# A change to a kernel

A Trainium2 kernel in Tile. Each change is traced through the code before it is run; then its result is given, and at the end why.

## The inputs

From the reference program:

~~~python
D_MODEL = 1024
BATCH = 1
SEQ = 256
DEPTH = 2
PLE_DIM = 256
D_FF = 2816
RMS_EPS = 1e-6
N_NORMS = 8
LRU_HEADS = 6
LRU_HEAD_DIM = 64
LRU_WIDTH = LRU_HEADS * LRU_HEAD_DIM
CONV_WIDTH = 4
LRU_C = 8.0
MLSTM_HEADS = 4
MLSTM_HEAD_DIM = 64
MLSTM_WIDTH = MLSTM_HEADS * MLSTM_HEAD_DIM
MLSTM_CHUNK = 64
RWKV_HEADS = 6
RWKV_HEAD_DIM = 64
RWKV_WIDTH = RWKV_HEADS * RWKV_HEAD_DIM
DECAY_LORA = 64
ICLR_LORA = 64
GATE_LORA = 128
GN_EPS = 64e-5
D_MIX = LRU_WIDTH + MLSTM_WIDTH + RWKV_WIDTH
RWKV_SPLITS = (RWKV_WIDTH, RWKV_WIDTH, RWKV_WIDTH, DECAY_LORA, ICLR_LORA, GATE_LORA)
N_RWKV_COLS = 3 * RWKV_WIDTH + DECAY_LORA + ICLR_LORA + GATE_LORA
MIXER_SPLITS = (LRU_WIDTH, LRU_WIDTH,
                MLSTM_WIDTH, MLSTM_WIDTH, MLSTM_WIDTH, MLSTM_WIDTH, MLSTM_HEADS, MLSTM_HEADS,
                N_RWKV_COLS)
N_IN = 2 * LRU_WIDTH + 4 * MLSTM_WIDTH + 2 * MLSTM_HEADS + N_RWKV_COLS
kernel_name = "hymba_style_lru_mlstm_rwkv7_trunk"
~~~

The reference program's inputs, by name, type and shape:

~~~text
x: float32 [1, 256, 1024]
p: float32 [2, 1, 256, 256]
norm_g: float32 [2, 8, 1024]
ffn_w_in: float32 [2, 2, 1024, 5632]
ffn_w_out: float32 [2, 2, 2816, 1024]
w_in: float32 [2, 1024, 3208]
w_out: float32 [2, 1024, 1024]
lru_conv_w: float32 [2, 4, 384]
lru_conv_b: float32 [2, 384]
lru_w_a: float32 [2, 6, 64, 64]
lru_b_a: float32 [2, 384]
lru_w_x: float32 [2, 6, 64, 64]
lru_b_x: float32 [2, 384]
lru_lambda: float32 [2, 384]
m_b_i: float32 [2, 4]
m_b_f: float32 [2, 4]
m_norm: float32 [2, 256]
rw_mu: float32 [2, 1408]
rw_w0: float32 [2, 384]
rw_w_up: float32 [2, 64, 384]
rw_a0: float32 [2, 384]
rw_a_up: float32 [2, 64, 384]
rw_g_up: float32 [2, 128, 384]
rw_k_k: float32 [2, 384]
rw_k_a: float32 [2, 384]
rw_r_k: float32 [2, 6, 64]
rw_ln_w: float32 [2, 384]
rw_ln_b: float32 [2, 384]
ple_w_proj: float32 [2, 256, 1024]
ple_w_gate: float32 [2, 1024, 1024]
~~~

## The kernel

This version passes the check below. Parts that the changes do not touch are left out, as marked.

~~~python
from contextlib import ExitStack
import concourse.bass as bass
import concourse.tile as tile
from concourse import mybir
from concourse._compat import with_exitstack
F32 = mybir.dt.float32
F32R = mybir.dt.float32r
I32 = mybir.dt.int32
BF16 = mybir.dt.bfloat16
AF = mybir.ActivationFunctionType
ALU = mybir.AluOpType
AX = mybir.AxisListType
NOSYNC = mybir.DependencyInfo(mybir.DependencyClass.NoSync, mybir.DependencyReason.DATA)
L = 2
D = 1024
T = 256
FF = 2816
NG = FF // 256
KF = FF // 128
CW = 1024
NB = 6
ST = 3
SKEW = 3
UNITS = [0, 1, 2, 3, 4, 5, 6, 7, 8, 9, 21, 11, 12, 13, 14, 15, 16, 17, 18, 19, 20, 10]
DEC = 0.6065306597126334
EPS = 1e-6
GN_EPS = 64e-5
GELU_C = 0.7978845608028654
C_G, C_CW, C_CB, C_BA, C_BX, C_LAM = 0, 32, 44, 47, 50, 53
C_MU, C_W0, C_A0, C_KK, C_KA, C_RK, C_BI, C_BF = 56, 67, 70, 73, 76, 79, 82, 83
NP = 84
@with_exitstack
def trunk(ctx: ExitStack, tc: tile.TileContext, a: dict, out: bass.AP):
    nc = tc.nc
    pe, act, dve, pool = nc.tensor, nc.scalar, nc.vector, nc.gpsimd
    mul, add, sub, amax, amin = ALU.mult, ALU.add, ALU.subtract, ALU.max, ALU.min
    def mk(name, bufs=1, **kw):
        return ctx.enter_context(tc.tile_pool(name=name, bufs=bufs, **kw))
    const = mk("const")
    par = mk("par")
    xp = mk("xp")
    wp = mk("wp")
    tp = mk("tp")
    psp = mk("psp", 8, space=bass.MemoryType.PSUM)
    def acc_ps(i=0):
        return psp.tile([128, 512], F32, name="ac", tag=f"ac{i}", bufs=2)
    def ps():
        return psp.tile([128, 512], F32, name="bk", tag="bk", bufs=4)
    def mm(o, lhsT, rhs, start=True, stop=True):
        return pe.matmul(o, lhsT=lhsT, rhs=rhs, start=start, stop=stop)
    def cload(name, shape, src=None):
        t = const.tile(shape, F32, name=name)
        nc.sync.dma_start(out=t, in_=a[name] if src is None else src)
        return t
    ctx.enter_context(tc.manual_schedule())
    x = [xp.tile([128, D], F32, name=f"x{m}") for m in range(2)]
# ... lines 57 to 67 left out
    bsel = cst[:, 898:900]
    nhalf = cst[:, 900:916]
    sel4 = const.tile([4, 512], F32, name="sel4")
    ones4 = const.tile([4, 256], F32, name="ones4")
    def powm(dst, src, n):
        pool.tensor_tensor(out=dst, in0=src, in1=nhalf[:, :n], op=ALU.pow)
    seq = []
    for l in range(L):
        def ffn_w(f):
            r = [a["w1b"][l, f, c] for c in range(4)]
            r += [a["w1a"][l, f, i, s] for i in range(KF - 2) for s in range(2)]
            return r + [a["w2"][l, f, h, c] for h in range(2) for c in range(KF // 2)]
# ... lines 80 to 88 left out
        st, ready = [], []
    def pump(n=1):
        while n > 0 and W.split < len(seq) and W.split - W.freed < NB:
            while W.dma < min(len(seq), W.split + ST):
                t = wp.tile([128, CW], F32, name="st", tag="st", bufs=ST)
                nc.sync.dma_start(out=t, in_=seq[W.dma])
                W.st.append(t)
                W.dma += 1
            t = W.st.pop(0)
            hi = wp.tile([128, CW], F32R, name="hi", tag="hi", bufs=NB)
            act.activation(hi, t, AF.Copy)
            lo = wp.tile([128, CW], F32R, name="lo", tag="lo", bufs=NB)
            dve.tensor_tensor(out=lo, in0=t, in1=hi.bitcast(F32), op=sub)
            W.ready.append((hi, lo))
            W.split += 1
            n -= 1
    def take():
        if not W.ready:
            pump(1)
        W.taken += 1
        return W.ready.pop(0)
    def free(n=1):
        W.freed += n
    def params(l):
        P = {}
        prm = prm_all[l]
        P["prm"] = prm
        d = par.tile([128, 40], F32, name="drv", tag="drv", bufs=2)
        P["omu"] = d[:, 0:11]
        pool.tensor_scalar(out=d[:, 0:11], in0=prm[:, C_MU:C_MU + 11], scalar1=-1.0, scalar2=1.0, op0=mul, op1=add)
        for j, (k, c) in enumerate((("hba", C_BA), ("hbx", C_BX), ("hw0", C_W0), ("ha0", C_A0), ("hka", C_KA))):
            P[k] = d[:, 11 + 3 * j:14 + 3 * j]
            pool.tensor_scalar(out=P[k], in0=prm[:, c:c + 3], scalar1=0.5, scalar2=None, op0=mul)
        P["oka"] = d[:, 26:29]
        pool.tensor_scalar(out=P["oka"], in0=prm[:, C_KA:C_KA + 3], scalar1=-0.5, scalar2=1.0, op0=mul, op1=add)
        P["rks"] = d[:, 32:38].rearrange("p (a b) -> p a b", a=3)
        for p in range(3):
            pool.tensor_scalar(out=P["rks"][:, p, :], in0=bsel, scalar1=prm[:, C_RK + p:C_RK + p + 1], scalar2=None, op0=mul)
        lam = prm[:, C_LAM:C_LAM + 3]
        w = par.tile([128, 24], F32, name="spw", tag="spw", bufs=2)
        nl, ab, e, u, r, ln, cr = (w[:, 3 * i:3 * i + 3] for i in range(7))
        dve.tensor_scalar(out=nl, in0=lam, scalar1=-1.0, scalar2=None, op0=mul)
        dve.tensor_tensor(out=ab, in0=lam, in1=nl, op=amin)
        act.activation(e, ab, AF.Exp)
        log1p(u, r, ln, cr, e)
        P["nl4"] = d[:, 29:32]
        dve.scalar_tensor_tensor(out=ln, in0=nl, scalar=0.0, in1=ln, op0=amax, op1=add)
        dve.tensor_scalar(out=P["nl4"], in0=ln, scalar1=-4.0, scalar2=None, op0=mul)
        return P
    def param_loads(l, P):
        for n, sh in (("wau", [128, 384]), ("gup", [128, 384]), ("lw", [128, 2, 3, 128])):
            P[n] = par.tile(sh, F32, name=n, tag=n, bufs=1)
            nc.sync.dma_start(out=P[n], in_=a[n][l])
        P["row"] = par.tile([128, 1024], F32, name="row", tag="row", bufs=1)
        nc.sync.dma_start(out=P["row"], in_=a["row"][l].partition_broadcast(128))
    def log1p(u, r, ln, cr, e):
        dve.tensor_scalar(out=u, in0=e, scalar1=1.0, scalar2=None, op0=add)
        act.activation(ln, u, AF.Ln)
        dve.reciprocal(out=r, in_=u)
        dve.scalar_tensor_tensor(out=cr, in0=u, scalar=-1.0, in1=e, op0=add, op1=sub)
        dve.tensor_tensor(out=cr, in0=cr, in1=r, op=mul)
        dve.tensor_tensor(out=ln, in0=ln, in1=cr, op=sub)
    def gain_row(l, n):
        g = par.tile([128, D], F32, name="pg", tag="pg", bufs=1)
        nc.sync.dma_start(out=g, in_=a["ng"][l, n].partition_broadcast(128))
        return g
    def stats(m):
        st = tp.tile([128, 8], F32, name="nst", tag="nst", bufs=4)
        for h in range(2):
            jk = tp.tile([128, 512], BF16, name="jk", tag="jk", bufs=2)
            act.activation(jk, x[m][:, 512 * h:512 * h + 512], AF.Square, accum_out=st[:, 4 + h:5 + h])
        pool.tensor_tensor(out=st[:, 0:1], in0=st[:, 4:5], in1=st[:, 5:6], op=add)
        pool.tensor_scalar(out=st[:, 1:2], in0=st[:, 0:1], scalar1=1.0 / D, scalar2=EPS, op0=mul, op1=add)
        powm(st[:, 2:3], st[:, 1:2], 1)
        return st[:, 2:3]
    def new_xT():
        xh = xp.tile([128, 8, T], F32R, name="xTh", tag="xTh", bufs=1)
        xl = xp.tile([128, 8, T], F32R, name="xTl", tag="xTl", bufs=1)
        return xh, xl
    def norm_T(m, xn, xh, xl, gcol, prm):
        r = stats(m)
        for q in range(2):
            s = slice(512 * q, 512 * q + 512)
            dve.tensor_scalar(out=xn[:, s], in0=x[m][:, s], scalar1=r, scalar2=None, op0=mul)
            b = ps()
            for j in range(4):
                k = 4 * q + j
                pe.transpose(b[:, 128 * j:128 * j + 128], xn[:, 128 * k:128 * k + 128], idn)
            for j in range(4):
                k = 4 * q + j
                g = prm[:, gcol + k:gcol + k + 1]
                s_ = b[:, 128 * j:128 * j + 128]
                h = xh[:, k, 128 * m:128 * m + 128]
                act.activation(h, s_, AF.Copy, scale=g)
                dve.scalar_tensor_tensor(out=xl[:, k, 128 * m:128 * m + 128], in0=s_, scalar=g, in1=h.bitcast(F32),
                                         op0=mul, op1=sub)
    def mm_tok(o, xh, xl, k0, m, w, first, last):
        wh, wl = w
        s = slice(128 * m, 128 * m + 128)
        for j in range(2):
            c = slice(512 * j, 512 * j + 512)
            mm(o, xh[:, k0 + j, s], wh[:, c], first and j == 0, False)
            mm(o, xh[:, k0 + j, s], wl[:, c], False, False)
            mm(o, xl[:, k0 + j, s], wh[:, c], False, last and j == 1)
    def mm_feat(o, xh, xl, w):
        wh, wl = w
        for k in range(8):
            s = slice(128 * k, 128 * k + 128)
            mm(o, wh[:, s], xh[:, k, :], k == 0, False)
            mm(o, wh[:, s], xl[:, k, :], False, False)
            mm(o, wl[:, s], xh[:, k, :], False, k == 7)
    def ytile():
        return tp.tile([128, 512], F32, name="yt", tag="yt", bufs=4)
    class Post:
        def __init__(self, gB, c_ss, c_eps):
            self.gB, self.c = gB, (c_ss, c_eps)
            self.st = [tp.tile([128, 8], F32, name="pst", tag="pst", bufs=4) for m in range(2)]
            self.t = [[None, None], [None, None]]
        def feed(self, m, h, src, inplace=False):
            jk = tp.tile([128, 512], BF16, name="jk", tag="jk", bufs=2)
            act.activation(jk, src, AF.Square, accum_out=self.st[m][:, h:h + 1])
            t = self.t[m][h] = src if inplace else ytile()
            dve.tensor_tensor(out=t, in0=src, in1=self.gB[:, 512 * h:512 * h + 512], op=mul)
        def finish(self, m):
            st = self.st[m]
            pool.tensor_tensor(out=st[:, 2:3], in0=st[:, 0:1], in1=st[:, 1:2], op=add)
            pool.tensor_scalar(out=st[:, 3:4], in0=st[:, 2:3], scalar1=self.c[0], scalar2=self.c[1], op0=mul, op1=add)
            powm(st[:, 4:5], st[:, 3:4], 1)
            for h in range(2):
                s = slice(512 * h, 512 * h + 512)
                dve.scalar_tensor_tensor(out=x[m][:, s], in0=self.t[m][h], scalar=st[:, 4:5], in1=x[m][:, s],
                                         op0=mul, op1=add)
    def tok_first(before, ac, xn, xh, xl, gcol, prm):
        ws = []
        for m in range(2):
            before(m)
            norm_T(m, xn(m), xh, xl, gcol, prm)
            for c in range(4):
                if m == 0:
                    ws.append(take())
                mm_tok(ac[m], xh, xl, 2 * c, m, ws[c], c == 0, c == 3)
                if m == 1:
                    free()
        pump(2)
    def ffn(l, f, P, fp, before):
        prm = P["prm"]
        xh, xl = new_xT()
        gcol = C_G + 8 * (0 if f == 0 else 2)
        hh = fp.tile([128, KF, T], F32R, name="hh", tag="hh", bufs=1)
        hl = fp.tile([128, KF, T], F32R, name="hl", tag="hl", bufs=1)
        def ft(shape, name, bufs=2):
            return fp.tile(shape, F32, name=name, tag=name, bufs=bufs)
        def swiglu(h2, gps, ups):
            th, s = ft([128, 256], "th"), ft([128, 256], "sg")
            act.activation(th, gps, AF.Tanh, scale=0.5)
            dve.scalar_tensor_tensor(out=s, in0=th, scalar=1.0, in1=gps, op0=add, op1=mul)
            dve.tensor_tensor(out=h2, in0=s, in1=ups, op=mul)
        ac = [acc_ps(), acc_ps()]
        xn = fp.tile([128, 2, D], F32, name="xn", tag="xn", bufs=1)
        tok_first(before, ac, lambda m: xn[:, m, :], xh, xl, gcol, prm)
        gB = gain_row(l, 1 if f == 0 else 5)
        h2 = []
        for m in range(2):
            h2.append(ft([128, 256], "h2"))
            swiglu(h2[m], ac[m][:, 0:256], ac[m][:, 256:512])
            pump(1)
        pend = None
        def evac(p):
            i, g, u = p
            t = ft([128, 256], "h2")
            swiglu(t, g[:, 0:T], u[:, 0:T])
            act.activation(hh[:, i, :], t, AF.Copy)
            dve.tensor_tensor(out=hl[:, i, :], in0=t, in1=hh[:, i, :].bitcast(F32), op=sub)
# ... lines 262 to 280 left out
        NC = KF // 2
# ... lines 282 to 303 left out
        def close(m):
            post.feed(m, 1, ac[m])
            post.finish(m)
        return close
    def mixer(l, P, mp, before):
        prm = P["prm"]
        xh, xl = new_xT()
        gB = [None]
        def slot(i, shape, name):
            return mp.tile(shape, F32, name=name, tag=f"s{i}", bufs=1)
        def mt(shape, name, bufs=1):
            return mp.tile(shape, F32, name=name, tag=name, bufs=bufs)
        def col(c):
            return prm[:, c:c + 1]
        done = set()
        Q = {}
        def need(*u):
            while not all(i in done for i in u):
                yield
        def shift(b, dst, mu):
            act.activation(dst, b, AF.Copy, scale=P["omu"][:, mu:mu + 1])
            dve.scalar_tensor_tensor(out=dst[:, 1:T], in0=b[:, 0:T - 1], scalar=col(C_MU + mu), in1=dst[:, 1:T],
                                     op0=mul, op1=add)
        def c4(v):
            return v.rearrange("p (n s) -> p n s", n=4)
        def rwkv():
            zk, zr, zv = (slot(i, [128, 3, T], n) for i, n in ((0, "zk"), (1, "zr"), (2, "zv")))
            wd = mt([128, T], "wd")
            cs = slot(3, [128, 3, T], "cs")
            e1p = slot(4, [128, 3, 4, 65], "e1p")
            e2 = slot(5, [128, 3, T], "e2")
            tha = slot(6, [128, 3, T], "tha")
            sq = slot(7, [128, 3, T], "sq")
            AR = mt([128, 3, 2, T], "AR")
            bt = slot(9, [128, 3, T], "bt")
            kt = slot(10, [128, 3, T], "kt")
            pool.memset(e1p[:, :, :, 0:1], 1.0)
# ... lines 341 to 355 left out
            for p in range(3):
                s = slice(T * (p % 2), T * (p % 2) + T)
                act.activation(cs[:, p, :], bw[p // 2][:, s], AF.Tanh, scale=0.5, bias=P["hw0"][:, p:p + 1])
                dve.tensor_scalar(out=cs[:, p, :], in0=cs[:, p, :], scalar1=1.0, scalar2=None, op0=add)
                dve.tensor_tensor_scan(out=cs[:, p, :], data0=smask, data1=cs[:, p, :], initial=0.0, op0=mul, op1=add)
            for p in range(3):
                s = slice(T * (p % 2), T * (p % 2) + T)
                act.activation(tha[:, p, :], ba[p // 2][:, s], AF.Tanh, scale=0.5, bias=P["ha0"][:, p:p + 1])
            gd = mt([128, T], "wd")
            Q[10] = lambda b: shift(b, gd, 10)
            yield
            for p in range(3):
                act.activation(e1p[:, p, :, 1:65], c4(cs[:, p, :]), AF.Exp, scale=-0.5 * DEC)
                act.activation(e2[:, p, :], cs[:, p, :], AF.Exp, scale=0.5 * DEC)
            kmod = slot(3, [128, 3, T], "kmod")
            ssb = acc_ps(1)
            ssv = ssb[:, 0:12].rearrange("p (m h) -> p m h", m=2)
# ... lines 373 to 399 left out
            def rtile(p):
                dve.tensor_tensor(out=c4(AR[:, p, 1, :]), in0=c4(zr[:, p, :]), in1=e1p[:, p, :, 1:65], op=mul)
                pool.tensor_tensor(out=rk[:, p, :], in0=zr[:, p, :], in1=kmod[:, p, :], op=mul)
            def bonus(p):
                for m in range(2):
                    mm(bov[:, m, 2 * p:2 * p + 2], rk[:, p, 128 * m:128 * m + 128], P["rks"][:, p, :])
# ... lines 406 to 420 left out
            MA = mt([128, 3, 2, 2, 2, 2, 64], "MA")
# ... lines 422 to 435 left out
            def diag(p):
                U = MA[:, p].rearrange("p e m k a t -> p (e m) (k a t)")
                act.activation(Dt[p], U[:, :, 0:32], AF.Copy, scale=rma)
                dve.scalar_tensor_tensor(out=Dt[p], in0=U[:, :, 32:64], scalar=rmb, in1=Dt[p], op0=mul, op1=add)
                dve.tensor_tensor(out=Zt[p], in0=Dt[p], in1=lvl[0].unsqueeze(1).to_broadcast([128, 4, 32]), op=mul)
                dve.tensor_tensor(out=Zt[p], in0=Zt[p], in1=id32.unsqueeze(1).to_broadcast([128, 4, 32]), op=add)
                dve.transpose(out=ZT[p], in_=Zt[p])
            tokB, tokK, tokV = (slot(i, [128, 3, 2, 128], n) for i, n in ((0, "tokB"), (1, "tokK"), (5, "tokV")))
            RH = [mt([128, 2, 2, 2, 64], f"RH{p}") for p in range(3)]
# ... lines 445 to 471 left out
            def step1(p):
                b = ps()
                for u in range(4):
                    for q in range(4):
                        r = slice(32 * q, 32 * q + 32)
                        mm(b[r, 32 * u:32 * u + 32], Dt[p][r, u, :], ZT[p][r, u, :])
                act.activation(W1[p].rearrange("p u j -> p (u j)"), b[:, 0:128], AF.Copy)
            def step2(p, lv):
                b = ps()
                for u in range(4):
                    for q in range(4):
                        r = slice(32 * q, 32 * q + 32)
                        mm(b[r, 128 + 32 * u:160 + 32 * u], W1[p][r, u, :], Zt[p][r, u, :])
                dve.copy_predicated(Zt[p], lvl[lv].bitcast(I32).unsqueeze(1).to_broadcast([128, 4, 32]),
                                    b[:, 128:256].rearrange("p (u j) -> p u j", u=4))
                dve.transpose(out=ZT[p], in_=Zt[p])
# ... lines 488 to 539 left out
            for p in range(3):
                b = ps()
                for u in range(4):
                    for c in range(2):
                        r = slice(64 * c, 64 * c + 64)
                        mm(b[r, 128 * u:128 * u + 128], Zf[r, p, u, :], RH[p][r, u // 2, u % 2].rearrange("p g j -> p (g j)"))
                act.activation(RH[p].rearrange("p e m g j -> p (e m g j)"), b, AF.Copy)
            yield
            G = RH
            QT = slot(3, [128, 3, 4, 64], "QT")
            FT = slot(7, [128, 3, 4, 64], "FT")
            PH = slot(2, [128, 3, 4, 64], "PH")
            S = mt([128, 3, 3, 64], "S")
            for p in range(3):
                for c in range(2):
                    r = slice(64 * c, 64 * c + 64)
                    b = ps()
                    bv = b.rearrange("p (m k j) -> p m k j", m=2, k=4)
                    for m in range(2):
                        n = 2 * m + c
                        for e in range(2):
                            o_ = slice(64 * e, 64 * e + 64)
                            ga, gv = G[p][r, e, m, 0, :], G[p][r, e, m, 1, :]
                            tb, tk, tv = (t_[r, p, m, 64 * e:64 * e + 64] for t_ in (tokB, tokK, tokV))
                            if n > 0:
                                mm(bv[o_, m, 0, :], ga, MA[r, p, e, m, 0, 1, :])
                            if n in (1, 2):
                                mm(bv[o_, m, 1, :], ga, tb)
                            if n < 3:
                                mm(bv[o_, m, 2, :], tb, gv, True, False)
                                mm(bv[o_, m, 2, :], tk, tv, False, True)
                    for m in range(2):
                        n = 2 * m + c
                        if n in (1, 2):
                            dve.tensor_tensor(out=FT[:, p, n, :], in0=bv[:, m, 1, :], in1=id64, op=add)
                        if n < 3:
                            dst = S[:, p, 0, :] if n == 0 else PH[:, p, n, :]
                            act.activation(dst, bv[:, m, 2, :], AF.Copy, scale=e1p[:, p, n, 64:65])
                        if n > 0:
                            dve.tensor_tensor(out=QT[:, p, n, :], in0=bv[:, m, 0, :],
                                              in1=AR[:, p, 1, 64 * n:64 * n + 64], op=add)
            yield
            Y = slot(8, [128, 2, 6, 64], "Y")
            yb = [None] * 3
            def state(n):
                b = ps()
                for p in range(3):
                    for e in range(2):
                        r = slice(64 * e, 64 * e + 64)
                        mm(b[r, 64 * p:64 * p + 64], FT[r, p, n, :], S[r, p, n - 1, :])
                    dve.scalar_tensor_tensor(out=S[:, p, n, :], in0=b[:, 64 * p:64 * p + 64], scalar=e1p[:, p, n, 64:65],
                                             in1=PH[:, p, n, :], op0=mul, op1=add)
            def ylocal(p):
                b = ps()
                for e in range(2):
                    for m in range(2):
                        for c in range(2):
                            r = slice(64 * c, 64 * c + 64)
                            u = 2 * m + e
                            ov = b[r, 64 * u:64 * u + 64]
                            mm(ov, MA[r, p, e, m, 0, 1, :], G[p][r, e, m, 1, :], True, False)
                            mm(ov, MA[r, p, e, m, 1, 1, :], tokV[r, p, m, 64 * e:64 * e + 64], False, True)
                act.activation(Y[:, :, 2 * p:2 * p + 2, :], b[:, 0:256].rearrange("p (m e j) -> p m e j", m=2, e=2), AF.Copy)
            def ystate(n, b):
                m, c = n // 2, n % 2
                for e in range(2):
                    r = slice(64 * e, 64 * e + 64)
                    for p in range(3):
                        mm(b[e][64 * c:64 * c + 64, 64 * p:64 * p + 64], QT[r, p, n, :], S[r, p, n - 1, :])
            def yadd(m, b):
                r = slice(64 if m == 0 else 0, 128)
                yv = Y[:, m].rearrange("p (q e) j -> p q e j", e=2)
                for e in range(2):
                    dve.tensor_tensor(out=yv[r, :, e, :], in0=yv[r, :, e, :],
                                      in1=b[e][r, 0:192].rearrange("p (q j) -> p q j", q=3), op=add)
# ... lines 615 to 620 left out
            ylocal(2)
            b0 = [ps(), ps()]
            ystate(1, b0)
            yadd(0, b0)
            lwg = slot(9, [128, 2, 384], "lwg")
            bvg = slot(10, [128, 2, 384], "bvg")
            lnw, lnb = P["row"][:, 0:384], P["row"][:, 384:768]
            yield from need(10)
            act.activation(gd, gd, AF.Tanh, scale=0.5)
            dve.tensor_scalar(out=gd, in0=gd, scalar1=1.0, scalar2=None, op0=add)
            yield
            b1 = [ps(), ps()]
            ystate(2, b1)
            ystate(3, b1)
# ... lines 635 to 643 left out
            yield
            bg = [ps(), ps()]
            for m in range(2):
                mm(bg[m][:, 0:384], gd[:, 128 * m:128 * m + 128], P["gup"])
            for m in range(2):
                dve.scalar_tensor_tensor(out=lwg[:, m, :], in0=bg[m][:, 0:384], scalar=0.5, in1=lnw, op0=mul, op1=mul)
                dve.scalar_tensor_tensor(out=bvg[:, m, :], in0=bg[m][:, 0:384], scalar=0.5, in1=bvg[:, m, :], op0=mul, op1=mul)
            sqy = slot(6, [128, 2, 6, 64], "sqy")
            gn = mt([128, 4, 2, 6], "gn")
            def b6(v):
                return v.unsqueeze(2).to_broadcast([128, 6, 64])
            for m in range(2):
                dve.tensor_reduce(out=gn[:, 0, m, :], in_=Y[:, m], op=add, axis=AX.X)
                dve.tensor_scalar(out=gn[:, 1, m, :], in0=gn[:, 0, m, :], scalar1=1.0 / 64, scalar2=None, op0=mul)
                dve.tensor_tensor(out=Y[:, m], in0=Y[:, m], in1=b6(gn[:, 1, m, :]), op=sub)
                act.activation(sqy[:, m], Y[:, m], AF.Square)
# ... lines 660 to 668 left out
        def mlstm():
# ... lines 670 to 678 left out
            def gates(b):
                act.activation(gf, b[32:36, :], AF.Identity, bias=prm[0:4, C_BF:C_BF + 1])
                act.activation(gi, b[0:4, :], AF.Identity, bias=prm[0:4, C_BI:C_BI + 1])
# ... lines 682 to 688 left out
            yield from need(21)
            gs = mt([36, T], "mgs")
            pool.memset(gs, 0.0)
            dve.scalar_tensor_tensor(out=ge, in0=gf, scalar=-1.0, in1=gf, op0=mul, op1=amin)
            act.activation(ge, ge, AF.Exp)
            gr, gl = (mt([4, T], f"mh{i}") for i in range(2))
            yield
            log1p(gu, gr, gl, ge, ge)
            yield
            dve.scalar_tensor_tensor(out=gf, in0=gf, scalar=0.0, in1=gl, op0=amin, op1=sub)
            dve.tensor_tensor_scan(out=gu, data0=ones4, data1=gf, initial=0.0, op0=mul, op1=add)
            dve.tensor_tensor(out=gs[0:4, :], in0=gi, in1=gu, op=sub)
            mx = gr
            dve.tensor_tensor_scan(out=mx, data0=gs[0:4, :], data1=gs[0:4, :], initial=0.0, op0=amax, op1=amax)
            dve.tensor_tensor(out=gl, in0=gu, in1=mx, op=add)
            act.activation(gs[32:36, :], gl, AF.Exp, scale=-1.0)
            yield
            b = ps()
            for m in range(2):
                pe.transpose(b[:, 64 * m:64 * m + 36], gs[:, 128 * m:128 * m + 128], idn[0:36, 0:36])
            gt = mt([128, 2, 36], "mgt")
            act.activation(gt, b[:, 0:128].rearrange("p (m j) -> p m j", m=2)[:, :, 0:36], AF.Copy)
            yield from need(11, 12, 13, 14)
            nd = [acc_ps(1), acc_ps(1)]
# ... lines 713 to 751 left out
        def lru():
            B = {}
            def buf(s, n):
                if n not in B:
                    B[n] = slot(s, [128, 3, T], n)
                return B[n]
            def conv(b, i):
                xa = buf(3, "lxa")
                cw = C_CW + 4 * i
                v = xa[:, i, :]
                act.activation(v, b, AF.Identity, scale=col(cw + 3), bias=col(C_CB + i))
                for d in (1, 2, 3):
                    dve.scalar_tensor_tensor(out=v[:, d:T], in0=b[:, 0:T - d], scalar=col(cw + 3 - d), in1=v[:, d:T],
                                             op0=mul, op1=add)
            def gates(i):
                g2 = ps()
                for s in range(2):
                    mm(g2[:, T * s:T * s + T], P["lw"][:, s, i, :], xa[:, i, :])
                n4 = P["nl4"][:, i:i + 1]
                t0 = mt([128, T], "t1", 2)
                act.activation(t0, g2[:, 0:T], AF.Tanh, scale=0.5, bias=P["hba"][:, i:i + 1])
                act.activation(gi[:, i, :], g2[:, T:2 * T], AF.Tanh, scale=0.5, bias=P["hbx"][:, i:i + 1])
                act.activation(la[:, i, :], t0, AF.Exp, scale=n4, bias=n4)
                act.activation(t0, t0, AF.Tanh, scale=n4, bias=n4)
                dve.scalar_tensor_tensor(out=gi[:, i, :], in0=gi[:, i, :], scalar=1.0, in1=xa[:, i, :], op0=add, op1=mul)
                pool.tensor_tensor(out=lt[:, i, :], in0=la[:, i, :], in1=la[:, i, :], op=mul)
                dve.scalar_tensor_tensor(out=lt[:, i, :], in0=lt[:, i, :], scalar=1.0, in1=t0, op0=add, op1=mul)
            def gelu(b, i):
                gx = buf(10, "lgx")
                t0 = mt([128, T], "t1", 2)
                act.activation(t0, b, AF.Square)
                dve.tensor_scalar(out=t0, in0=t0, scalar1=0.044715, scalar2=1.0, op0=mul, op1=add)
                dve.tensor_tensor(out=t0, in0=b, in1=t0, op=mul)
                act.activation(t0, t0, AF.Tanh, scale=GELU_C)
                dve.scalar_tensor_tensor(out=gx[:, i, :], in0=t0, scalar=1.0, in1=b, op0=add, op1=mul)
            for i in range(3):
                Q[15 + i] = lambda b, i=i: conv(b, i)
                Q[18 + i] = lambda b, i=i: gelu(b, i)
            yield from need(15)
            xa, la, lt, gi = buf(3, "lxa"), slot(7, [128, 3, T], "la"), slot(8, [128, 3, T], "lt"), slot(6, [128, 3, T], "li")
            for i in range(3):
                yield from need(15 + i)
                gates(i)
                yield
            for i in range(3):
                act.activation(lt[:, i, :], lt[:, i, :], AF.Sqrt, scale=-1.0)
            for i in range(3):
                dve.scalar_tensor_tensor(out=gi[:, i, :], in0=gi[:, i, :], scalar=0.5, in1=lt[:, i, :], op0=mul, op1=mul)
                dve.tensor_tensor_scan(out=la[:, i, :], data0=la[:, i, :], data1=gi[:, i, :], initial=0.0, op0=mul, op1=add)
            yield from need(18, 19, 20)
            gx = buf(10, "lgx")
            for i in range(3):
                dve.scalar_tensor_tensor(out=gx[:, i, :], in0=gx[:, i, :], scalar=0.5, in1=la[:, i, :], op0=mul, op1=mul)
            R["ya"] = gx
        R = {}
        ac = [acc_ps(), acc_ps()]
        xn_ = mp.tile([128, 2, D], F32, name="xn", tag="MA", bufs=1)
        tok_first(before, ac, lambda m: xn_[:, m, :], xh, xl, C_G + 8, prm)
        gB[0] = gain_row(l, 3)
        param_loads(l, P)
        threads = [rwkv(), mlstm(), lru()]
        def tick():
            for g in list(threads):
                if next(g, 0) == 0:
                    threads.remove(g)
        tick()
        pend = None
        for u in UNITS + [None]:
            if u is not None:
                b = acc_ps()[:, 0:T]
                mm_feat(b, xh, xl, take())
                free()
            if pend:
                Q[pend[0]](pend[1])
                done.add(pend[0])
            tick()
            pump(1)
            pend = (u, b)
        while "ya" not in R or "hn" not in R:
            tick()
        yh, yl = new_xT()
        def split_T(b, k, m):
            s = slice(128 * m, 128 * m + 128)
            act.activation(yh[:, k, s], b, AF.Copy)
            dve.tensor_tensor(out=yl[:, k, s], in0=b, in1=yh[:, k, s].bitcast(F32), op=sub)
# ... lines 837 to 848 left out
        for h in range(2):
            for c in range(2):
                w = take()
                for m in range(2):
                    mm_tok(oa[h][m], yh, yl, 2 * c, m, w, c == 0, False)
                free()
                tick()
                pump(1)
        while threads:
            tick()
        Y = R["Y"]
        ws = [(h, c, take()) for h in range(2) for c in (2, 3)]
        for m in range(2):
            b = ps()
# ... lines 863 to 873 left out
        def close(m):
            for h in range(2):
                post.feed(m, h, oa[h][m])
            post.finish(m)
        return close
    def ple(l, P, mp, before):
        prm = P["prm"]
        pT = mp.tile([128, 2, T], F32, name="pT", tag="pT", bufs=1)
        nc.sync.dma_start(out=pT, in_=a["p"][l])
        ph = mp.tile([128, 2, T], F32R, name="ph", tag="ph", bufs=1)
        pl = mp.tile([128, 2, T], F32R, name="pl", tag="pl", bufs=1)
        act.activation(ph, pT, AF.Copy)
        dve.tensor_tensor(out=pl, in0=pT, in1=ph.bitcast(F32), op=sub)
        pb = [mp.tile([128, D], F32, name=f"pp{m}", tag=f"pp{m}", bufs=1) for m in range(2)]
        for h in range(2):
            w = take()
            for m in range(2):
                b = ps()
                mm_tok(b, ph, pl, 0, m, w, True, True)
                act.activation(pb[m][:, 512 * h:512 * h + 512], b, AF.Copy)
            free()
        xh, xl = new_xT()
        ac = [[acc_ps(h), acc_ps(h)] for h in range(2)]
        xn_ = mp.tile([128, 2, D], F32, name="xn", tag="xn", bufs=1)
        tok_first(before, ac[0], lambda m: xn_[:, m, :], xh, xl, C_G + 24, prm)
        gB = gain_row(l, 7)
        post = Post(gB, 1.0 / D, 4.0 * EPS)
        def gate(m, h):
            th = ytile()
            act.activation(th, ac[h][m], AF.Tanh, scale=0.5)
            dve.scalar_tensor_tensor(out=th, in0=th, scalar=1.0, in1=pb[m][:, 512 * h:512 * h + 512], op0=add, op1=mul)
            post.feed(m, h, th, True)
        for m in range(2):
            gate(m, 0)
        ws = [take() for c in range(4)]
        for m in range(2):
            for c in range(4):
                mm_tok(ac[1][m], xh, xl, 2 * c, m, ws[c], c == 0, c == 3)
                if m == 1:
                    free()
        def close(m):
            gate(m, 1)
            post.finish(m)
        return close
    Ps = [params(l) for l in range(L)]
    nc.sync.dma_start(out=sel4, in_=a["sel4"])
    pool.memset(ones4, 1.0)
    def start(m):
        if m == 0:
            pump(3)
    close = start
    plan = [("f0", 0), ("mix", 0), ("f1", 0), ("ple", 0), ("f0", 1), ("mix", 1), ("f1", 1), ("ple", 1)]
    for group in (plan[0:1], plan[1:2], plan[2:5], plan[5:6], plan[6:8]):
        with tc.tile_pool(name="".join(k for k, _ in group), bufs=1, reuse_waits="tile") as gp:
# ... lines 928 to 938 left out
def _layout(inp):
    import numpy as np
    f = np.float32
    A = lambda n: np.asarray(inp[n])
# ... lines 943 to 968 left out
    def outw(n):
        return A(n).reshape(L, 4, 2, 128, 2, 512).transpose(0, 4, 1, 3, 2, 5).reshape(L, 2, 4, 128, CW)
# ... lines 971 to 973 left out
    prm = np.zeros((L, 128, NP), f)
# ... lines 975 to 1021 left out
def kernel(**inputs):
# ... lines 1023 to 1027 left out
    for n, v in arr.items():
        arrays[f"in_{n}"] = v
        aps[n] = nc.dram_tensor(f"in_{n}", v.shape, mybir.dt.from_np(v.dtype), kind="ExternalInput").ap()
    out = nc.dram_tensor("out_0", (2, 128, D), F32, kind="ExternalOutput").ap()
# ... lines 1032 to 1036 left out
~~~

## The check

Each version is built for the chip and then run in the instruction-level simulator with its race detector on. The run must end, and the outputs must be finite and agree with the reference within bounds. A version can fail by a data race, a semaphore race, a deadlock, NaN or inf, wrong values, a read of memory that it has not written, or a refusal by the build. The simulator fills memory that was never written with NaN and refuses most reads of bytes that still belong to an earlier tile. Tile gives a tile its slot at its first write; tiles of one tag take their slots in the order in which the code first writes them, while other ready work may be reordered; a deadlock over slots is found when the kernel is built. The race detector takes semaphore waits and drains, with what follows from them, as order. Queue order serves between TensorE's matmuls and transposes, except in the row-tile case below; on another engine it does not order a compute instruction's write after an earlier compute instruction's read, whatever the distance. It also counts as data races, when nothing orders them, two engines on one PSUM bank and 32-partition quadrant, reads included; two matmuls from different row tiles of one tiling mode into one bank and quadrant; and two Pool instructions in which different Q7 cores both read or both write the same 16 partitions, the cores being counted from each operand's start partition. A wait on an engine's compute instruction covers its earlier compute instructions. Most reads of SBUF or PSUM bytes last written under another tensor's name are refused, padding included.

## Change 1, to the kernel above

~~~diff
--- before.py
+++ after.py
@@ -21,7 +21,7 @@
 NB = 6
 ST = 3
 SKEW = 3
-UNITS = [0, 1, 2, 3, 4, 5, 6, 7, 8, 9, 21, 11, 12, 13, 14, 15, 16, 17, 18, 19, 20, 10]
+UNITS = [0, 1, 2, 3, 4, 5, 6, 7, 8, 9, 21, 11, 12, 13, 14, 10, 15, 16, 17, 18, 19, 20]
 DEC = 0.6065306597126334
 EPS = 1e-6
 GN_EPS = 64e-5
@@ -68,7 +68,6 @@
     bsel = cst[:, 898:900]
     nhalf = cst[:, 900:916]
     sel4 = const.tile([4, 512], F32, name="sel4")
-    ones4 = const.tile([4, 256], F32, name="ones4")
     def powm(dst, src, n):
         pool.tensor_tensor(out=dst, in0=src, in1=nhalf[:, :n], op=ALU.pow)
     seq = []
@@ -143,45 +142,46 @@
         nc.sync.dma_start(out=P["row"], in_=a["row"][l].partition_broadcast(128))
     def log1p(u, r, ln, cr, e):
         dve.tensor_scalar(out=u, in0=e, scalar1=1.0, scalar2=None, op0=add)
-        act.activation(ln, u, AF.Ln)
         dve.reciprocal(out=r, in_=u)
         dve.scalar_tensor_tensor(out=cr, in0=u, scalar=-1.0, in1=e, op0=add, op1=sub)
         dve.tensor_tensor(out=cr, in0=cr, in1=r, op=mul)
+        act.activation(ln, u, AF.Ln)
         dve.tensor_tensor(out=ln, in0=ln, in1=cr, op=sub)
-    def gain_row(l, n):
-        g = par.tile([128, D], F32, name="pg", tag="pg", bufs=1)
+    def gain_row(l, n, tag):
+        g = par.tile([128, D], F32, name=tag, tag=tag, bufs=1)
         nc.sync.dma_start(out=g, in_=a["ng"][l, n].partition_broadcast(128))
         return g
+    def rstd(st, i, ss, c, eps):
+        pool.tensor_scalar(out=st[:, i + 1:i + 2], in0=ss[0], scalar1=c, scalar2=eps, op0=mul, op1=add)
+        pool.tensor_scalar(out=st[:, i + 2:i + 3], in0=ss[1], scalar1=c, scalar2=st[:, i + 1:i + 2], op0=mul, op1=add)
+        powm(st[:, i:i + 1], st[:, i + 2:i + 3], 1)
+    def sumsq(src, dst):
+        jk = tp.tile([128, 512], BF16, name="jk", tag="jk", bufs=1)
+        act.activation(jk, src, AF.Square, accum_out=dst)
     def stats(m):
         st = tp.tile([128, 8], F32, name="nst", tag="nst", bufs=4)
         for h in range(2):
-            jk = tp.tile([128, 512], BF16, name="jk", tag="jk", bufs=2)
-            act.activation(jk, x[m][:, 512 * h:512 * h + 512], AF.Square, accum_out=st[:, 4 + h:5 + h])
-        pool.tensor_tensor(out=st[:, 0:1], in0=st[:, 4:5], in1=st[:, 5:6], op=add)
-        pool.tensor_scalar(out=st[:, 1:2], in0=st[:, 0:1], scalar1=1.0 / D, scalar2=EPS, op0=mul, op1=add)
-        powm(st[:, 2:3], st[:, 1:2], 1)
-        return st[:, 2:3]
+            sumsq(x[m][:, 512 * h:512 * h + 512], st[:, 4 + h:5 + h])
+        rstd(st, 0, (st[:, 4:5], st[:, 5:6]), 1.0 / D, EPS)
+        return st[:, 0:1]
     def new_xT():
         xh = xp.tile([128, 8, T], F32R, name="xTh", tag="xTh", bufs=1)
         xl = xp.tile([128, 8, T], F32R, name="xTl", tag="xTl", bufs=1)
         return xh, xl
-    def norm_T(m, xn, xh, xl, gcol, prm):
-        r = stats(m)
+    def norm_T(m, r, g, xn, xh, xl):
+        ms = slice(128 * m, 128 * m + 128)
         for q in range(2):
             s = slice(512 * q, 512 * q + 512)
-            dve.tensor_scalar(out=xn[:, s], in0=x[m][:, s], scalar1=r, scalar2=None, op0=mul)
+            dve.scalar_tensor_tensor(out=xn[:, s], in0=x[m][:, s], scalar=r, in1=g[:, s], op0=mul, op1=mul)
+        for q in range(2):
             b = ps()
             for j in range(4):
                 k = 4 * q + j
                 pe.transpose(b[:, 128 * j:128 * j + 128], xn[:, 128 * k:128 * k + 128], idn)
-            for j in range(4):
-                k = 4 * q + j
-                g = prm[:, gcol + k:gcol + k + 1]
-                s_ = b[:, 128 * j:128 * j + 128]
-                h = xh[:, k, 128 * m:128 * m + 128]
-                act.activation(h, s_, AF.Copy, scale=g)
-                dve.scalar_tensor_tensor(out=xl[:, k, 128 * m:128 * m + 128], in0=s_, scalar=g, in1=h.bitcast(F32),
-                                         op0=mul, op1=sub)
+            bv = b.rearrange("p (k t) -> p k t", k=4)
+            k = slice(4 * q, 4 * q + 4)
+            act.activation(xh[:, k, ms], bv, AF.Copy)
+            dve.tensor_tensor(out=xl[:, k, ms], in0=bv, in1=xh[:, k, ms].bitcast(F32), op=sub)
     def mm_tok(o, xh, xl, k0, m, w, first, last):
         wh, wl = w
         s = slice(128 * m, 128 * m + 128)
@@ -190,9 +190,9 @@
             mm(o, xh[:, k0 + j, s], wh[:, c], first and j == 0, False)
             mm(o, xh[:, k0 + j, s], wl[:, c], False, False)
             mm(o, xl[:, k0 + j, s], wh[:, c], False, last and j == 1)
-    def mm_feat(o, xh, xl, w):
+    def mm_feat(o, xh, xl, w, ks=range(8)):
         wh, wl = w
-        for k in range(8):
+        for k in ks:
             s = slice(128 * k, 128 * k + 128)
             mm(o, wh[:, s], xh[:, k, :], k == 0, False)
             mm(o, wh[:, s], xl[:, k, :], False, False)
@@ -205,35 +205,37 @@
             self.st = [tp.tile([128, 8], F32, name="pst", tag="pst", bufs=4) for m in range(2)]
             self.t = [[None, None], [None, None]]
         def feed(self, m, h, src, inplace=False):
-            jk = tp.tile([128, 512], BF16, name="jk", tag="jk", bufs=2)
-            act.activation(jk, src, AF.Square, accum_out=self.st[m][:, h:h + 1])
+            sumsq(src, self.st[m][:, h:h + 1])
             t = self.t[m][h] = src if inplace else ytile()
             dve.tensor_tensor(out=t, in0=src, in1=self.gB[:, 512 * h:512 * h + 512], op=mul)
         def finish(self, m):
             st = self.st[m]
-            pool.tensor_tensor(out=st[:, 2:3], in0=st[:, 0:1], in1=st[:, 1:2], op=add)
-            pool.tensor_scalar(out=st[:, 3:4], in0=st[:, 2:3], scalar1=self.c[0], scalar2=self.c[1], op0=mul, op1=add)
-            powm(st[:, 4:5], st[:, 3:4], 1)
+            rstd(st, 4, (st[:, 0:1], st[:, 1:2]), *self.c)
             for h in range(2):
                 s = slice(512 * h, 512 * h + 512)
                 dve.scalar_tensor_tensor(out=x[m][:, s], in0=self.t[m][h], scalar=st[:, 4:5], in1=x[m][:, s],
                                          op0=mul, op1=add)
-    def tok_first(before, ac, xn, xh, xl, gcol, prm):
+    def tok_first(before, ac, g, xn, xh, xl):
         ws = []
+        before(0)
+        r = stats(0)
+        pump(1)
+        norm_T(0, r, g, xn(0), xh, xl)
+        before(1)
         for m in range(2):
-            before(m)
-            norm_T(m, xn(m), xh, xl, gcol, prm)
+            if m == 1:
+                norm_T(1, r, g, xn(1), xh, xl)
             for c in range(4):
                 if m == 0:
                     ws.append(take())
                 mm_tok(ac[m], xh, xl, 2 * c, m, ws[c], c == 0, c == 3)
                 if m == 1:
                     free()
+            if m == 0:
+                r = stats(1)
         pump(2)
     def ffn(l, f, P, fp, before):
-        prm = P["prm"]
         xh, xl = new_xT()
-        gcol = C_G + 8 * (0 if f == 0 else 2)
         hh = fp.tile([128, KF, T], F32R, name="hh", tag="hh", bufs=1)
         hl = fp.tile([128, KF, T], F32R, name="hl", tag="hl", bufs=1)
         def ft(shape, name, bufs=2):
@@ -245,8 +247,11 @@
             dve.tensor_tensor(out=h2, in0=s, in1=ups, op=mul)
         ac = [acc_ps(), acc_ps()]
         xn = fp.tile([128, 2, D], F32, name="xn", tag="xn", bufs=1)
-        tok_first(before, ac, lambda m: xn[:, m, :], xh, xl, gcol, prm)
-        gB = gain_row(l, 1 if f == 0 else 5)
+        tok_first(before, ac, pre.pop(0), lambda m: xn[:, m, :], xh, xl)
+        gB = gain_row(l, 1 if f == 0 else 5, "pg")
+        pre.append(gain_row(l, 2 if f == 0 else 6, "qg"))
+        if f == 0:
+            param_loads(l, P)
         h2 = []
         for m in range(2):
             h2.append(ft([128, 256], "h2"))
@@ -328,7 +333,7 @@
             return v.rearrange("p (n s) -> p n s", n=4)
         def rwkv():
             zk, zr, zv = (slot(i, [128, 3, T], n) for i, n in ((0, "zk"), (1, "zr"), (2, "zv")))
-            wd = mt([128, T], "wd")
+            wd = slot(8, [128, T], "wd")
             cs = slot(3, [128, 3, T], "cs")
             e1p = slot(4, [128, 3, 4, 65], "e1p")
             e2 = slot(5, [128, 3, T], "e2")
@@ -361,8 +366,11 @@
             for p in range(3):
                 s = slice(T * (p % 2), T * (p % 2) + T)
                 act.activation(tha[:, p, :], ba[p // 2][:, s], AF.Tanh, scale=0.5, bias=P["ha0"][:, p:p + 1])
-            gd = mt([128, T], "wd")
-            Q[10] = lambda b: shift(b, gd, 10)
+            gds = []
+            def gate_in(b):
+                gds.append(mt([128, T], "t1", 2))
+                shift(b, gds[0], 10)
+            Q[10] = gate_in
             yield
             for p in range(3):
                 act.activation(e1p[:, p, :, 1:65], c4(cs[:, p, :]), AF.Exp, scale=-0.5 * DEC)
@@ -550,6 +558,7 @@
             FT = slot(7, [128, 3, 4, 64], "FT")
             PH = slot(2, [128, 3, 4, 64], "PH")
             S = mt([128, 3, 3, 64], "S")
+            bh = [ps(), ps()]
             for p in range(3):
                 for c in range(2):
                     r = slice(64 * c, 64 * c + 64)
@@ -561,33 +570,36 @@
                             o_ = slice(64 * e, 64 * e + 64)
                             ga, gv = G[p][r, e, m, 0, :], G[p][r, e, m, 1, :]
                             tb, tk, tv = (t_[r, p, m, 64 * e:64 * e + 64] for t_ in (tokB, tokK, tokV))
+                            if n in (1, 2):
+                                mm(bv[o_, m, 1, :], ga, tb)
                             if n > 0:
                                 mm(bv[o_, m, 0, :], ga, MA[r, p, e, m, 0, 1, :])
-                            if n in (1, 2):
-                                mm(bv[o_, m, 1, :], ga, tb)
                             if n < 3:
-                                mm(bv[o_, m, 2, :], tb, gv, True, False)
-                                mm(bv[o_, m, 2, :], tk, tv, False, True)
+                                hv = bh[c][o_, 128 * p + 64 * m:128 * p + 64 * m + 64]
+                                mm(hv, tb, gv, True, False)
+                                mm(hv, tk, tv, False, True)
                     for m in range(2):
                         n = 2 * m + c
                         if n in (1, 2):
                             dve.tensor_tensor(out=FT[:, p, n, :], in0=bv[:, m, 1, :], in1=id64, op=add)
-                        if n < 3:
-                            dst = S[:, p, 0, :] if n == 0 else PH[:, p, n, :]
-                            act.activation(dst, bv[:, m, 2, :], AF.Copy, scale=e1p[:, p, n, 64:65])
                         if n > 0:
                             dve.tensor_tensor(out=QT[:, p, n, :], in0=bv[:, m, 0, :],
                                               in1=AR[:, p, 1, 64 * n:64 * n + 64], op=add)
+            for n in range(3):
+                for p in range(3):
+                    dst = S[:, p, 0, :] if n == 0 else PH[:, p, n, :]
+                    act.activation(dst, bh[n % 2][:, 128 * p + 64 * (n // 2):128 * p + 64 * (n // 2) + 64], AF.Copy,
+                                   scale=e1p[:, p, n, 64:65])
             yield
             Y = slot(8, [128, 2, 6, 64], "Y")
             yb = [None] * 3
             def state(n):
-                b = ps()
                 for p in range(3):
+                    b = ps()
                     for e in range(2):
                         r = slice(64 * e, 64 * e + 64)
-                        mm(b[r, 64 * p:64 * p + 64], FT[r, p, n, :], S[r, p, n - 1, :])
-                    dve.scalar_tensor_tensor(out=S[:, p, n, :], in0=b[:, 64 * p:64 * p + 64], scalar=e1p[:, p, n, 64:65],
+                        mm(b[r, 0:64], FT[r, p, n, :], S[r, p, n - 1, :])
+                    dve.scalar_tensor_tensor(out=S[:, p, n, :], in0=b[:, 0:64], scalar=e1p[:, p, n, 64:65],
                                              in1=PH[:, p, n, :], op0=mul, op1=add)
             def ylocal(p):
                 b = ps()
@@ -622,10 +634,11 @@
             b0 = [ps(), ps()]
             ystate(1, b0)
             yadd(0, b0)
-            lwg = slot(9, [128, 2, 384], "lwg")
-            bvg = slot(10, [128, 2, 384], "bvg")
+            lbg = mt([128, 2, 2, 384], "AR")
+            lwg, bvg = lbg[:, 0], lbg[:, 1]
             lnw, lnb = P["row"][:, 0:384], P["row"][:, 384:768]
             yield from need(10)
+            gd = gds[0]
             act.activation(gd, gd, AF.Tanh, scale=0.5)
             dve.tensor_scalar(out=gd, in0=gd, scalar1=1.0, scalar2=None, op0=add)
             yield
@@ -648,7 +661,7 @@
             for m in range(2):
                 dve.scalar_tensor_tensor(out=lwg[:, m, :], in0=bg[m][:, 0:384], scalar=0.5, in1=lnw, op0=mul, op1=mul)
                 dve.scalar_tensor_tensor(out=bvg[:, m, :], in0=bg[m][:, 0:384], scalar=0.5, in1=bvg[:, m, :], op0=mul, op1=mul)
-            sqy = slot(6, [128, 2, 6, 64], "sqy")
+            sqy = slot(7, [128, 2, 6, 64], "sqy")
             gn = mt([128, 4, 2, 6], "gn")
             def b6(v):
                 return v.unsqueeze(2).to_broadcast([128, 6, 64])
@@ -691,17 +704,17 @@
             pool.memset(gs, 0.0)
             dve.scalar_tensor_tensor(out=ge, in0=gf, scalar=-1.0, in1=gf, op0=mul, op1=amin)
             act.activation(ge, ge, AF.Exp)
-            gr, gl = (mt([4, T], f"mh{i}") for i in range(2))
-            yield
-            log1p(gu, gr, gl, ge, ge)
-            yield
-            dve.scalar_tensor_tensor(out=gf, in0=gf, scalar=0.0, in1=gl, op0=amin, op1=sub)
-            dve.tensor_tensor_scan(out=gu, data0=ones4, data1=gf, initial=0.0, op0=mul, op1=add)
+            gr = mt([4, T], "mh0")
+            yield
+            log1p(gu, gr, gr, ge, ge)
+            yield
+            dve.scalar_tensor_tensor(out=gf, in0=gf, scalar=0.0, in1=gr, op0=amin, op1=sub)
+            dve.tensor_tensor_scan(out=gu, data0=gf, data1=gs[0:4, :], initial=0.0, op0=add, op1=add)
             dve.tensor_tensor(out=gs[0:4, :], in0=gi, in1=gu, op=sub)
             mx = gr
             dve.tensor_tensor_scan(out=mx, data0=gs[0:4, :], data1=gs[0:4, :], initial=0.0, op0=amax, op1=amax)
-            dve.tensor_tensor(out=gl, in0=gu, in1=mx, op=add)
-            act.activation(gs[32:36, :], gl, AF.Exp, scale=-1.0)
+            dve.tensor_tensor(out=gf, in0=gu, in1=mx, op=add)
+            act.activation(gs[32:36, :], gf, AF.Exp, scale=-1.0)
             yield
             b = ps()
             for m in range(2):
@@ -756,7 +769,7 @@
                     B[n] = slot(s, [128, 3, T], n)
                 return B[n]
             def conv(b, i):
-                xa = buf(3, "lxa")
+                xa = buf(6, "lxa")
                 cw = C_CW + 4 * i
                 v = xa[:, i, :]
                 act.activation(v, b, AF.Identity, scale=col(cw + 3), bias=col(C_CB + i))
@@ -777,7 +790,7 @@
                 pool.tensor_tensor(out=lt[:, i, :], in0=la[:, i, :], in1=la[:, i, :], op=mul)
                 dve.scalar_tensor_tensor(out=lt[:, i, :], in0=lt[:, i, :], scalar=1.0, in1=t0, op0=add, op1=mul)
             def gelu(b, i):
-                gx = buf(10, "lgx")
+                gx = buf(1, "lgx")
                 t0 = mt([128, T], "t1", 2)
                 act.activation(t0, b, AF.Square)
                 dve.tensor_scalar(out=t0, in0=t0, scalar1=0.044715, scalar2=1.0, op0=mul, op1=add)
@@ -788,7 +801,7 @@
                 Q[15 + i] = lambda b, i=i: conv(b, i)
                 Q[18 + i] = lambda b, i=i: gelu(b, i)
             yield from need(15)
-            xa, la, lt, gi = buf(3, "lxa"), slot(7, [128, 3, T], "la"), slot(8, [128, 3, T], "lt"), slot(6, [128, 3, T], "li")
+            xa, la, lt, gi = buf(6, "lxa"), slot(9, [128, 3, T], "la"), slot(10, [128, 3, T], "lt"), slot(0, [128, 3, T], "li")
             for i in range(3):
                 yield from need(15 + i)
                 gates(i)
@@ -799,27 +812,31 @@
                 dve.scalar_tensor_tensor(out=gi[:, i, :], in0=gi[:, i, :], scalar=0.5, in1=lt[:, i, :], op0=mul, op1=mul)
                 dve.tensor_tensor_scan(out=la[:, i, :], data0=la[:, i, :], data1=gi[:, i, :], initial=0.0, op0=mul, op1=add)
             yield from need(18, 19, 20)
-            gx = buf(10, "lgx")
+            gx = buf(1, "lgx")
             for i in range(3):
                 dve.scalar_tensor_tensor(out=gx[:, i, :], in0=gx[:, i, :], scalar=0.5, in1=la[:, i, :], op0=mul, op1=mul)
             R["ya"] = gx
         R = {}
         ac = [acc_ps(), acc_ps()]
         xn_ = mp.tile([128, 2, D], F32, name="xn", tag="MA", bufs=1)
-        tok_first(before, ac, lambda m: xn_[:, m, :], xh, xl, C_G + 8, prm)
-        gB[0] = gain_row(l, 3)
-        param_loads(l, P)
+        tok_first(before, ac, pre.pop(0), lambda m: xn_[:, m, :], xh, xl)
+        gB[0] = gain_row(l, 3, "pg")
+        pre.append(gain_row(l, 4, "qg"))
         threads = [rwkv(), mlstm(), lru()]
-        def tick():
+        rw = threads[0]
+        def tick(which=None):
             for g in list(threads):
-                if next(g, 0) == 0:
+                if which in (None, g) and next(g, 0) == 0:
                     threads.remove(g)
         tick()
         pend = None
         for u in UNITS + [None]:
             if u is not None:
                 b = acc_ps()[:, 0:T]
-                mm_feat(b, xh, xl, take())
+                w = take()
+                mm_feat(b, xh, xl, w, range(4))
+                tick(rw)
+                mm_feat(b, xh, xl, w, range(4, 8))
                 free()
             if pend:
                 Q[pend[0]](pend[1])
@@ -851,8 +868,8 @@
                 w = take()
                 for m in range(2):
                     mm_tok(oa[h][m], yh, yl, 2 * c, m, w, c == 0, False)
+                    tick(rw if m == 0 else None)
                 free()
-                tick()
                 pump(1)
         while threads:
             tick()
@@ -877,7 +894,6 @@
             post.finish(m)
         return close
     def ple(l, P, mp, before):
-        prm = P["prm"]
         pT = mp.tile([128, 2, T], F32, name="pT", tag="pT", bufs=1)
         nc.sync.dma_start(out=pT, in_=a["p"][l])
         ph = mp.tile([128, 2, T], F32R, name="ph", tag="ph", bufs=1)
@@ -895,8 +911,10 @@
         xh, xl = new_xT()
         ac = [[acc_ps(h), acc_ps(h)] for h in range(2)]
         xn_ = mp.tile([128, 2, D], F32, name="xn", tag="xn", bufs=1)
-        tok_first(before, ac[0], lambda m: xn_[:, m, :], xh, xl, C_G + 24, prm)
-        gB = gain_row(l, 7)
+        tok_first(before, ac[0], pre.pop(0), lambda m: xn_[:, m, :], xh, xl)
+        gB = gain_row(l, 7, "pg")
+        if l + 1 < L:
+            pre.append(gain_row(l + 1, 0, "qg"))
         post = Post(gB, 1.0 / D, 4.0 * EPS)
         def gate(m, h):
             th = ytile()
@@ -915,9 +933,9 @@
             gate(m, 1)
             post.finish(m)
         return close
+    pre = [gain_row(0, 0, "qg")]
     Ps = [params(l) for l in range(L)]
     nc.sync.dma_start(out=sel4, in_=a["sel4"])
-    pool.memset(ones4, 1.0)
     def start(m):
         if m == 0:
             pump(3)
~~~

### Trace

1. The diff in order:
 - UNITS: 10 moves to index 15, and 15..20 shift to 16..21.
 - `ones4` is deleted.
 - `log1p`: Ln moves after the correction.
 - `gain_row` takes a tag; new tag "qg".
 - `rstd` and `sumsq` are new; `jk` goes to bufs 1.
 - `norm_T` uses a gain row on DVE and splits four blocks at a time.
 - `mm_feat` gains `ks`.
 - `tok_first` is reordered with `pump(1)`.
 - `pre` queue added; `param_loads` moves into ffn f0.
 - `wd` goes to s8, and `gd` to tag "t1".
 - `bh`: two bk banks for the PH/S products; `state` takes a bank per p.
 - `lbg` goes in tag "AR", `sqy` in s7.
 - mlstm: `gl` merges into `gr`/`gf`, and the scan has new operands.
 - lru slots: lxa 6, la 9, lt 10, gi 0, lgx 1.
 - `tick(rw)` runs within units and between m in the output loop.

2. `log1p(gu, gr, gr, ge, ge)`: does r=ln lose the reciprocal? The order is u=e+1, r=1/u into gr, cr=(u-1)-e in ge, cr*=r, then Ln(u) into gr, then gr-ge. The reciprocal's last read precedes the Ln write. The params call uses distinct columns, so it keeps its values.

3. The scan: `data0=gf, data1=gs[0:4, :], op0=add, op1=add` gives state = (gf+state)+0. gs was zeroed by `pool.memset(gs, 0.0)`, and gs[0:4] is overwritten only in the next line. This equals the old ones*state+gf. `gf` then takes gu+mx after its last printed read. Lines 713-751, where `gl` or `ones4` might still be named, are left out.

4. `rstd`: stats uses i=0, writing columns 1, 2, 0 from 4, 5. finish uses i=4, writing 5, 6, 4 from 0, 1. Neither overwrites an input. The result is (ss0+ss1)*c+eps, to nhalf's power. Every read column is written earlier. All are SBUF operands on Pool, each core on its own partitions.

5. Gains: does the queue pair up? `pre` begins with norm 0. f0 pops 0 and pushes 2; mix pops 2 and pushes 4; f1 pops 4 and pushes 6; ple pops 6 and pushes (1,0). The old columns were C_G+0, +8, +16, +24, four norms in the same order. Each push follows `tok_first`, so the old qg tile has had its last read. At l=1 ple pushes nothing. The content of `ng` rows is partly left out (`_layout`).

6. `norm_T`: `bv` is [128,4,128] and `xh[:, k, ms]` is [128,4,128]. ACT writes F32R; DVE reads one PSUM and one SBUF input. DVE needs ACT's output, so the two do not read the bank together. xn is wholly written before the transposes.

7. `tok_first`: both `before` calls now precede the first matmul into the new ac pair. The previous ac0 pair is last read in close(0) and close(1) at the latest, so tag ac0 with two buffers is free. `pump(1)` is guarded by `W.split - W.freed < NB`; four taken tiles fit in six. At most four yt are live.

8. `bh`: are row tiles mixed in a bank? Operand rows are 64c, and `bh[c]` is indexed by c, so each bank has one row tile. Columns: p=0 uses 0:64 (m=0) and 64:128 (m=1); p=2 ends at 384. Each start/stop pair is adjacent, so a later start clears bits but not finished sums. Clearing bits and leaving data is what the Trainium skill states for `first_mm`. Reads: n=0 takes bh[0] at 128p, n=1 bh[1] at 128p, n=2 bh[0] at 128p+64. n=3 is neither written nor read. Both 64-row halves are written by e=0,1. Live bk tiles: 2+1 of 4, no yield inside; slots come from a free pool, so the held pair does not stop b from rotating. Whether mlstm holds two bk across a yield is left out.

9. `state`: three banks in turn, each read by DVE before the next p's read; the e halves go to different quadrants. Fits in four.

10. Unit 10: is Q[10] set in time? Its turn is at index 16. rwkv sets Q[10] right after the `tha` activations, before the `e1p` and `e2` exponentials, and it has two ticks per unit. `need(10)` precedes `gds[0]`. gd holds one t1 slot until the bg matmuls; every lru t0 is finished before the next one, so the second slot serves. Hidden t1 users cannot be checked.

11. Slots shared by lru and rwkv: could lru first-write a slot that rwkv still needs later in code order? Count rwkv ticks from the one at index 10. Now index 11 adds 2, and so on to 13 by index 16, 14 in the middle of 17. Then Q[15] writes lxa (s6), tick 15 runs rwkv, and lru's `gates(0)` writes gi (s0), la (s9), lt (s10). lgx (s1) comes at index 20.

12. The old version bounds what is hidden. There gi took s6 and la s7 by tick 7, so tha and sq were finished by then. lgx took s10 by tick 9, so kt had gone; bt's last reads are left out but bt and kt are created as a pair. So s6 and s10 close with room; s9 is likely.

13. s0 and s1 hold tokB and tokK, last read in the QT loop. In the old version FT (s7) had to follow la's last read at index 21, so the QT loop was tick 13 or later. For gi it must now be at most tick 15; for lgx at most tick 20. The yields in lines 488-539 are left out, so a tick of at most 15 is allowed but not proved. A later tick would leave gi waiting on reads further on.

14. The other direction: QT s3, FT s7, PH s2, Y s8 no longer share with lru, so rwkv can run ahead while lru is live. wd in s8 is finished before Y. sqy in s7 follows FT's last use in `state`.

15. `lbg`: 2*2*384=1536 floats, the same as AR's 3*2*256. AR's last printed read is in the QT loop, ahead of lbg. lwg is written whole before use; bvg's first write is in lines left out, as before.

16. `tick(rw)`: `which in (None, g)` picks only rwkv; a finished generator is gone from the list. The split `mm_feat` keeps start at k=0 and stop at k=7, with rwkv's matmuls going to other banks. Tag ac1: rwkv's ssb is taken and released earlier relative to mlstm's nd than before, which eases it.

17. `param_loads` in ffn f0 at l=1: the layer-0 mixer's reads come earlier in code, so the single buffers are reused after them. Space: qg adds 4 KiB; ones4, jk, wd and mh1 give back about 1 KiB each.

18. Weighing: no printed line yields a race, an unwritten read or a wrong index. The riskiest access is gi in s0 over tokB, supported by doubled rwkv ticks (15 before it) but not fully closed; if it breaks, the build finds a slot deadlock. The riskiest new PSUM access is `bh`, closed by `bh[c]` matching the row tile. The forecast is a pass.

Verdict before the run: it passes the check (chance of passing: 71 in 100).

### Result

The version passed the check.

## Why change 1 passed

A near version deadlocked:

~~~text
DeadlockException: Deadlock detected!
Tile lxa_3861 (needed by I-3862, InstActivation from kernel.py::775) is waiting for a slot of tag 's3' of pool 'mix' (bufs=1); all of that tag's slots are held by QT_3641.
Tile st_3984 (needed by I-3985, InstDMACopy from kernel.py::93) is waiting for a slot of tag 'st' (without tag= or offset=, a tile's tag is its name) of pool 'wp' (bufs=3); all of that tag's slots are held by st_3622, st_3800, st_3924.
Tile bk_3900 (needed by I-3902, InstMatmult from kernel.py::50) is waiting for a slot of tag 'bk' (without tag= or offset=, a tile's tag is its name) of pool 'psp' (bufs=4); all of that tag's slots are held by bk_3866, bk_3884, bk_3885, bk_3899.
[cut]
~~~

From that version to this one (the hunks that bear on the fault; 2 others are left out):

~~~diff
--- before.py
+++ after.py
@@ -22,5 +22,5 @@
 ST = 3
 SKEW = 3
-UNITS = [0, 1, 2, 3, 4, 5, 6, 7, 8, 9, 21, 11, 12, 13, 14, 15, 16, 17, 10, 18, 19, 20]
+UNITS = [0, 1, 2, 3, 4, 5, 6, 7, 8, 9, 21, 11, 12, 13, 14, 10, 15, 16, 17, 18, 19, 20]
 DEC = 0.6065306597126334
 EPS = 1e-6
@@ -635,6 +635,6 @@
             ystate(1, b0)
             yadd(0, b0)
-            lwg = slot(9, [128, 2, 384], "lwg")
-            bvg = slot(10, [128, 2, 384], "bvg")
+            lbg = mt([128, 2, 2, 384], "AR")
+            lwg, bvg = lbg[:, 0], lbg[:, 1]
             lnw, lnb = P["row"][:, 0:384], P["row"][:, 384:768]
             yield from need(10)
@@ -770,5 +770,5 @@
                 return B[n]
             def conv(b, i):
-                xa = buf(3, "lxa")
+                xa = buf(6, "lxa")
                 cw = C_CW + 4 * i
                 v = xa[:, i, :]
@@ -791,5 +791,5 @@
                 dve.scalar_tensor_tensor(out=lt[:, i, :], in0=lt[:, i, :], scalar=1.0, in1=t0, op0=add, op1=mul)
             def gelu(b, i):
-                gx = buf(10, "lgx")
+                gx = buf(1, "lgx")
                 t0 = mt([128, T], "t1", 2)
                 act.activation(t0, b, AF.Square)
@@ -802,5 +802,5 @@
                 Q[18 + i] = lambda b, i=i: gelu(b, i)
             yield from need(15)
-            xa, la, lt, gi = buf(3, "lxa"), slot(7, [128, 3, T], "la"), slot(8, [128, 3, T], "lt"), slot(6, [128, 3, T], "li")
+            xa, la, lt, gi = buf(6, "lxa"), slot(9, [128, 3, T], "la"), slot(10, [128, 3, T], "lt"), slot(0, [128, 3, T], "li")
             for i in range(3):
                 yield from need(15 + i)
~~~

Tile gives a slot at a tile's first write, and tiles of one tag take their slots in code order. With one buffer per tag, an lru tile that takes its slot after an rwkv tile must therefore share only with one whose last reader needs nothing queued behind the lru write.

The place that broke was lxa, first written by `act.activation(v, b, AF.Identity, ...)` in conv. The near version had `xa = buf(3, "lxa")`, the tag of `QT = slot(3, [128, 3, 4, 64], "QT")`. QT is read by `ystate` up to `ystate(3, b1)`, which stands after `yield from need(10)`; there unit 10 came after 15, 16 and 17.

The message shows the result: lxa waits for 's3', held by QT_3641, while 'bk' and 'st' are full as well. Likely QT's remaining `ystate` matmuls stood behind work that needed lxa; the printed message is cut before the cycle closes.

This version writes `xa = buf(6, "lxa")`. The other tiles go to s9, s10, s0 and s1, lwg and bvg move to "AR", and unit 10 moves ahead of 15. So lru no longer shares QT's, FT's or Y's tags. Which single edit suffices was not run.

On a chip. No chip run of this version is shown, and a pass in the simulator leaves that open.

The trace in hindsight. The forecast was right. Steps 11 to 14 decided it: 14 names QT in s3 as no longer shared, though 18 ranks gi over tokB as the riskiest access and leaves lxa aside.

Step 14 is wrong on one name: PH in s2 cannot "no longer share" with lru, whose old tiles were in s3, s6, s7, s8 and s10.

The count in step 17 holds: by shape, ones4, wd, mh1 and one buffer of jk are 1024 bytes per partition each. It forms no total, and wd and mh1 lie in the mixer's pool, so outside the mixer only 2 KiB come back against the 4 KiB of qg.

The result settles the doubts of steps 3, 8, 10, 12 and 13 over left-out lines: hidden `gl` uses, bk pressure, t1 users and the tick at which tokB is released. Steps 11 and 13 rested on assumed tick counts.

To carry over. When tiles of interleaved threads share a one-buffer tag, check that the earlier tile's last reader needs nothing issued after the later tile's first write, including waits such as `need(10)` and the order in UNITS.
